# A change to a kernel

A Trainium2 kernel in raw Bass. Each change is traced through the code before it is run; then its result is given, and at the end why.

## The inputs

From the reference program:

~~~python
D_MODEL = 1024
BATCH = 1
SEQ = 256
DEPTH = 2
GRID_W = 64
CTX_LEN = 256
EPS = 1e-6
M_HEADS = 4
M_DH = D_MODEL // M_HEADS
M_WIDTH = M_HEADS * M_DH
M_CHUNK = 128
A_HEADS = 8
A_DH = D_MODEL // (2 * A_HEADS)
A_WIDTH = A_HEADS * 2 * A_DH
Q_BLOCK = 128
ROPE_BASE = 10000.0
H_WIDTH = D_MODEL
H_EMB = 33
H_FFN = 64
H_DECAY_MIN_PCT = 0.3
H_DECAY_MAX_PCT = 1.5
SHORT_CONV = 3
N_EXPERTS = 32
N_GROUPS = 4
TOPK_GROUPS = 1
TOP_K = 2
D_EXPERT = 512
MOE_BLOCK = 128
IN_SPLITS = (M_WIDTH, M_WIDTH, M_WIDTH, M_WIDTH, 4 * M_HEADS,
             A_WIDTH, A_WIDTH, A_WIDTH,
             H_WIDTH, H_WIDTH, H_WIDTH,
             3 * D_MODEL)
D_IN = sum(IN_SPLITS)
kernel_name = 'hybrid_mlstm_diffattn_hyena_moe_dit'
~~~

The reference program's inputs, by name, type and shape:

~~~text
x: float32 [1, 256, 1024]
c: float32 [1, 1024]
ctx: float32 [1, 256, 1024]
c_ctx: float32 [1024]
mod_w: float32 [2, 1024, 6144]
mod_b: float32 [2, 6144]
norm1_g: float32 [2, 1024]
norm2_g: float32 [2, 1024]
w_in: float32 [2, 1024, 13328]
merge_b: float32 [2, 3072]
m_conv_w: float32 [2, 3, 2048]
m_conv_b: float32 [2, 2048]
m_gate_b: float32 [2, 16]
m_norm_g: float32 [2, 256]
a_qnorm_g: float32 [2, 64]
a_knorm_g: float32 [2, 64]
a_lambda: float32 [2, 4, 64]
a_subln_g: float32 [2, 128]
h_conv_w: float32 [2, 3, 3072]
h_conv_b: float32 [2, 3072]
h_ffn_w1: float32 [2, 33, 64]
h_ffn_b1: float32 [2, 64]
h_ffn_w2: float32 [2, 64, 64]
h_ffn_b2: float32 [2, 64]
h_ffn_w3: float32 [2, 64, 2048]
h_freq: float32 [2, 64]
h_decay: float32 [2, 2048]
h_bias: float32 [2, 1024]
w_br_m: float32 [2, 1024, 1024]
w_br_a: float32 [2, 1024, 1024]
w_br_h: float32 [2, 1024, 1024]
w_out: float32 [2, 1024, 1024]
router_w: float32 [1024, 32]
router_b: float32 [32]
e_w1: float32 [2, 32, 1024, 512]
e_w3: float32 [2, 32, 1024, 512]
e_w2: float32 [2, 32, 512, 1024]
~~~

## The kernel

This version passes the check below. Parts that the changes do not touch are left out, as marked.

~~~python
import math
from contextlib import ExitStack, contextmanager
import numpy as np
import concourse.bass as bass
from concourse import mybir
P = 128
D = 1024
KC = D // P
SEQ = 256
NTOK = 2 * SEQ
DEPTH = 2
EPS = 1e-6
# ... lines 13 to 16 left out
H_EMB, H_FFN = 33, 64
# ... lines 18 to 29 left out
LN_EXP = "natural_log_exp_and_others"
C_N1, C_N2, C_MB = 0, 8, 16
C_MCW, C_MCB = 40, 88
C_HCW, C_HCB, C_HBIAS = 104, 176, 200
# ... lines 34 to 77 left out
        self.A = A
@contextmanager
def stage(nc, *names):
    sems = [nc.alloc_semaphore(name) for name in names]
    yield sems
    for s in sems:
        nc.sync.sem_clear(s)
# ... lines 85 to 90 stand in the diff
    return last
def halves(K, hi_kib, lo_kib, n, chunks):
    shape = lambda a: a.rearrange("p (k t) -> p k t", k=chunks)
# ... lines 94 to 98 left out
def split_accumulate(pe, out, lhs, rhs, n, before=None):
# ... lines 100 to 105 left out
        last = pe.matmul(out, l_hi, r_lo, start=False, stop=(k == n - 1))
# ... lines 107 to 124 left out
def load_first(sp, K):
# ... lines 126 to 131 left out
    K.first.issue(sp, 5, K.X[:, :, :], K.A["xT"])
# ... lines 133 to 137 left out
def load_constants(sp, K):
    constants = [(K.ident, K.A["d_ident"]), (K.group64, K.A["d_group64"]),
# ... lines 140 to 143 left out
def filter_consts(K, l):
    A = K.A
    return [(K.f(180, SEQ)[0:H_EMB, :], A["d_zT"]), (K.f(181, H_FFN)[0:H_EMB, :], A["d_fw1"][l]),
            (K.f(181.25, H_FFN)[0:H_FFN, :], A["d_fw2"][l]), (K.f(181.5, 2), A["d_negt"]),
            (K.f(182, 2 * D)[0:H_FFN, :], A["d_fw3"][l]), (K.f(190, 2 * D), A["d_delta"][l]),
            (K.dft, A["d_dft"])]
# ... lines 150 to 159 stand in the diff
        delta_step = 19 if first else 10
        total = K.ps[:, 7, :]
        rstd = K.f(198, NTOK)
        arg = K.f(120, SEQ)[0:H_FFN, :]
        turns_i = K.i(121, SEQ)[0:H_FFN, :]
        turns = K.f(122, SEQ)[0:H_FFN, :]
        hid = [K.f(123, SEQ)[0:H_FFN, :], K.f(124, SEQ)[0:H_FFN, :]]
        hid_all, w3_all = K.f(124, SEQ), K.f(182, 2 * D)
        fix = K.f(125, SEQ)[0:H_FFN, :]
        decay = [K.f(126, 512), K.f(128, 512)]
        taps = K.f(130, 2 * 2 * D).rearrange("p (t n) -> p t n", t=2)
        taps2 = K.f(146, 2 * 2 * D).rearrange("p (t n) -> p t n", t=2)
        sums = K.f(146, 2 * 2 * D).rearrange("p (t n) -> p t n", t=2)
# ... lines 173 to 178 left out
        def _(sp):
# ... lines 180 to 190 left out
            if not first:
                sp.wait_ge(consts_in, 16)
                sp.wait_ge(late_consts_in, 16)
        @block.tensor
        def _(pe):
# ... lines 196 to 204 left out
            else:
                pe.wait_ge(consts_in, 16)
# ... lines 207 to 210 left out
            else:
                for k in range(KC):
                    pe.wait_ge(x_squared, k + 1)
                    last = pe.matmul(total, K.ones, K.H[:, k, :], start=(k == 0), stop=(k == KC - 1))
                last.then_inc(x_summed, 1)
            pe.wait_ge(sin_done, 1)
            pe.matmul(K.ps[0:H_FFN, 1, 0:SEQ], w2, hid[0], start=True, stop=True).then_inc(layer_done, 1)
            if first:
                pe.wait_ge(ones_set, 2)
                for k in range(KC):
                    pe.wait_ge(x_squared, k + 1)
                    last = pe.matmul(total, K.ones, K.H[:, k, :], start=(k == 0), stop=(k == KC - 1))
                last.then_inc(x_summed, 1)
# ... lines 224 to 228 left out
            pe.wait_ge(padded, 2)
            for tt in range(2):
                for n in range(4):
# ... lines 232 to 234 left out
                    t, c = slice(tt * P, tt * P + P), slice(n * 512, n * 512 + 512)
                    pe.matmul(K.ps[:, 2 + q % 4, :], hid_all[:, t], w3_all[:, c], start=True, stop=True).then_inc(hidden, 1)
# ... lines 237 to 240 left out
            pe.wait_ge(acts, 4)
            for c in range(KC):
                for q in range(4):
                    last = pe.matmul(K.ps[:, 6 - c // 4, c % 4 * P:c % 4 * P + P], taps2[:, q // 2, (q % 2) * D + c * P:(q % 2) * D + c * P + P],
# ... lines 245 to 251 stand in the diff
                last = accumulate(pe, K.ps[:, bank, :], lambda t: K.dft[:, cs, t, ft * P:ft * P + P],
                                  lambda t: sums[:, t, cs * D + half * 512:cs * D + half * 512 + 512], 2)
                last.then_inc(spectra_done, 1)
        @block.vector
        def _(v):
            ch = Chain(v, chain)
            if first:
                v.memset(K.ones, 1.0).then_inc(ones_set, 1)
                v.memset(K.eps, EPS).then_inc(ones_set, 1)
# ... lines 261 to 266 left out
            v.memset(hid_all[H_FFN:, :], 0.0).then_inc(padded, 1)
            v.memset(w3_all[H_FFN:, :], 0.0).then_inc(padded, 1)
# ... lines 269 to 272 left out
            for i, b in enumerate((C_FB1, C_FB2)):
# ... lines 274 to 279 left out
                ch.then(v.tensor_copy(turns, turns_i))
                ch.wait()
                for part in (two_pi_hi, two_pi_lo):
                    ch.then(v.scalar_tensor_tensor(out=arg, in0=turns, scalar=-part, in1=arg, op0=ALU.mult, op1=ALU.add))
                    ch.wait()
                for op, bound, turn in ((ALU.is_gt, math.pi, -2 * math.pi), (ALU.is_lt, -math.pi, 2 * math.pi)):
                    ch.then(v.tensor_scalar(fix, arg, bound, turn, op, ALU.mult))
                    ch.wait()
                    ch.then(v.tensor_tensor(arg, arg, fix, ALU.add))
                    ch.wait()
# ... lines 290 to 308 stand in the diff
                v.tensor_tensor(taps[:, q // 4, (q % 4) * 512:(q % 4) * 512 + 512], K.ps[:, 2 + q % 4, :], decay[q % 2],
                                ALU.mult).then_inc(taps_made, 1)
            if first:
# ... lines 312 to 317 left out
                for s in range(2):
                    v.scalar_tensor_tensor(out=K.gain[:, 0, 0, :, s], in0=K.mod[:, SC1:SC1 + KC, s], scalar=1.0,
# ... lines 320 to 341 stand in the diff
            def square():
                for k in range(KC):
                    act.activation(K.H[:, k, :], K.X[:, k, :], ACT.Square).then_inc(x_squared, 1)
            if first:
                K.first.wait(act, 0)
                act.activation(th, cT, ACT.Tanh, scale=0.5).then_inc(tanh_done, 1)
            else:
                square()
            for i in range(2):
                act.wait_ge(sin_in, i + 1)
                act.activation(hid[i], arg, ACT.Sin).then_inc(sin_done, 1)
# ... lines 353 to 360 stand in the diff
            for q in range(8):
                if q >= 2:
                    act.wait_ge(taps_made, q - 1)
                act.activation(decay[q % 2], delta[:, (q % 4) * 512:(q % 4) * 512 + 512], ACT.Exp,
                               scale=neg_t[:, q // 4:q // 4 + 1]).then_inc(decay_done, 1)
            act.wait_ge(taps_made, 8)
            for q in range(4):
                act.activation(taps2[:, q // 2, (q % 2) * D:(q % 2) * D + D], taps[:, q // 2, (q % 2) * D:(q % 2) * D + D],
                               ACT.Square).then_inc(acts, 1)
            def shift(k):
                act.wait_ge(scaled, k + 1)
                for s in range(2):
                    t = slice(s * SEQ, s * SEQ + SEQ)
                    act.activation(raw[:, k, t], raw[:, k, t], ACT.Identity, scale=K.gain[:, l, 0, k, s:s + 1],
                                   bias=K.mod[:, 48 * l + SH1 + k, s:s + 1]).then_inc(h_done, 1)
                if k >= 1:
                    act.wait_ge(h_done, 2 * k)
                    round_off(act, K.Hhi[:, k - 1, :], raw[:, k - 1, :]).then_inc(h_rounded, 1)
# ... lines 379 to 385 stand in the diff
            round_off(act, K.Hhi[:, KC - 1, :], raw[:, KC - 1, :]).then_inc(h_rounded, 1)
            for q in range(8):
                cs, ft, half = q // 4, q // 2 % 2, q % 2
                bank = (0, 1, 2, 3, 4, 5, 7, 6)[q]
                act.wait_ge(spectra_done, q + 1)
                act.activation(K.spec[:, cs, ft, half * 512:half * 512 + 512], K.ps[:, bank, :], ACT.Copy).then_inc(copied, 1)
            act.wait_ge(copied, 8)
            act.wait_ge(h_rounded, KC)
def stage_hyena(nc, K, l):
    t0, ns = spans(l)
    nt = ns * SEQ
    names = ("tile_in0", "tile_in1", "tile_used", "projected", "centred", "convolved", "z_ready", "z_turned",
             "z_copied", "analysed", "mixed", "synthesised", "descaled", "unit_out", "chain", "w_rounded", "w_split")
    with stage(nc, *names) as (tile_in0, tile_in1, tile_used, projected, centred, convolved, z_ready, z_turned,
                               z_copied, analysed, mixed, synthesised, descaled, unit_out, chain, w_rounded,
# ... lines 401 to 431 left out
        def _(pe):
# ... lines 433 to 440 left out
            def turn(u, s):
                pe.wait_ge(z_ready, u + 1)
                pe.wait_ge(z_copied, u)
                for q in range(2 * ns):
                    last = pe.transpose(turned[:, q * P:q * P + P], z[s][:, q * P:q * P + P], K.ident)
                last.then_inc(z_turned, 1)
# ... lines 447 to 480 left out
        def _(act):
# ... lines 482 to 489 left out
            def unit(u, s, more=True):
                for j, out in enumerate((x0[s], x1, vv)):
# ... lines 492 to 497 left out
                    act.activation(out, projection(j, s), ACT.Identity, scale=K.cols[:, l, bass.ds(col, 1)],
                                   bias=K.cols[:, l, bass.ds(u + (C_HCB + 8 * j), 1)]).then_inc(centred, 1)
# ... lines 500 to 507 left out
                act.activation(yc, back, ACT.Copy, scale=K.rn[:, bass.ds(u, 1)]).then_inc(descaled, 1)
# ... lines 509 to 561 left out
def stage_merge(nc, K, l, branch, first):
    t0, ns = spans(l)
    nt = ns * SEQ
    order = {2: 0, 1: 1, 0: 2}[branch]
    with stage(nc, "tile_in0", "tile_in1", "cond_in", "cond_tanh", "cond_ready", "mod_in0", "mod_in1", "modulated", "mod_step", "first_rounded", "first_split", "w_rounded", "w_split", "y_rounded", "y_split", "projected", "tanh_done", "gated",
# ... lines 567 to 604 left out
        def _(pe):
            pe.sem_inc(merged, 2)
            def unit(u, s, split_now=False):
# ... lines 608 to 614 left out
                split_accumulate(pe, K.ps[:, 2 * s + 1, 0:nt], lambda k: (w_hi[:, k, 0:P], w_lo[:, k, 0:P]),
                                 lambda k: (y_hi[:, k, t0:], y_lo[:, k, t0:]), KC,
                                 (lambda k: pe.wait_ge(y_split, k + 1)) if split_now else None).then_inc(projected, 1)
# ... lines 618 to 623 left out
        def _(act):
# ... lines 625 to 630 left out
            for k in range(KC):
                round_off(act, y_hi[:, k, t0:], K.YB[:, k, t0:]).then_inc(y_rounded, 1)
            weights(1, 1)
            if mod_tiles:
                act.wait_ge(cond_in, 16)
                act.activation(cond_th, cond, ACT.Tanh, scale=0.5).then_inc(cond_tanh, 1)
            def unit(u, s, more=True):
                act.wait_ge(projected, u * 2 + 1)
                act.wait_ge(merged, u + 1)
                act.activation(th[s], K.ps[:, 2 * s, 0:nt], ACT.Tanh, scale=0.5,
                               bias=K.half_mb[:, l, bass.ds(u + 8 * branch, 1)]).then_inc(tanh_done, 1)
# ... lines 642 to 650 left out
        def _(v):
# ... lines 652 to 657 left out
            for k in range(KC):
                v.wait_ge(y_rounded, k + 1)
                remainder(v, y_lo[:, k, t0:], K.YB[:, k, t0:], y_hi[:, k, t0:]).then_inc(y_split, 1)
# ... lines 661 to 707 left out
def stage_out(nc, K, l):
    t0, ns = spans(l)
    nt = ns * SEQ
    with stage(nc, "tile_in0", "tile_in1", "projected", "added", "squared", "summed", "w_rounded", "w_split", "y_rounded",
               "y_split") as (tile_in0, tile_in1, projected, added, squared, summed, w_rounded, w_split, y_rounded,
# ... lines 713 to 727 left out
        def _(pe):
            pe.sem_inc(added, 4 * ns)
            for u in range(KC // 2):
# ... lines 731 to 733 left out
                for c in range(2):
                    pe.wait_ge(added, (u * 2 + c + 1) * ns)
                    split_accumulate(pe, K.ps[:, 2 * s + c, 0:nt],
                                     lambda k: (w_hi[:, k, c * P:c * P + P], w_lo[:, k, c * P:c * P + P]),
                                     lambda k: (y_hi[:, k, t0:], y_lo[:, k, t0:]), KC,
                                     (lambda k: pe.wait_ge(y_split, k + 1)) if u == c == 0 else None).then_inc(projected, 1)
# ... lines 740 to 744 left out
        def _(act):
# ... lines 746 to 752 left out
            for k in range(KC):
                round_off(act, y_hi[:, k, t0:], K.Y[:, k, t0:]).then_inc(y_rounded, 1)
            weights(1)
            for u in range(KC // 2):
                for c in range(2):
                    act.wait_ge(added, (u * 2 + c + 5) * ns)
                    act.activation(K.H[:, u * 2 + c, t0:], K.X[:, u * 2 + c, t0:], ACT.Square).then_inc(squared, 1)
# ... lines 760 to 763 left out
        def _(v):
# ... lines 765 to 768 left out
            for k in range(KC):
                v.wait_ge(y_rounded, k + 1)
                remainder(v, y_lo[:, k, t0:], K.Y[:, k, t0:], y_hi[:, k, t0:]).then_inc(y_split, 1)
# ... lines 772 to 785 left out
def stage_attention(nc, K, l):
    t0, ns = spans(l)
# ... lines 788 to 791 left out
    names = ("consts_in", "tile_in0", "tile_in1", "lam_step", "lam_sum", "q_projected", "k_projected", "v_projected",
             "squared", "v_copied", "summed", "rooted", "normed", "rotated", "roped", "scored", "maxed", "exped",
             "weighted", "turned", "copied", "mixed", "o_squared", "o_summed", "o_rooted", "unit_out", "chain", "acts",
             "q_split", "zeroed", "root_logs", "o_logs", "w_rounded", "w_split", "vt_copied", "v_turned")
    with stage(nc, *names) as (consts_in, tile_in0, tile_in1, lam_step, lam_sum, q_projected, k_projected, v_projected,
# ... lines 797 to 833 left out
        def _(pe):
# ... lines 835 to 883 left out
            def turn(u, n):
                pe.wait_ge(weighted, u * nq + n + 1)
                pe.wait_ge(copied, u * nq + n)
                for b in range(qtiles[n][1] // P):
                    last = pe.transpose(K.ps[:, 6, b * P:b * P + P], w[n % 2][:, b * P:b * P + P], K.ident)
                last.then_inc(turned, 1)
# ... lines 890 to 937 left out
        def _(act):
# ... lines 939 to 957 left out
            def exps(u, n):
# ... lines 959 to 961 left out
                for c in range(2):
                    last = act.activation(pr[n % 2][:, c, 0:keys], K.ps[:, 4 + c, 0:keys], ACT.Exp, scale=A_DH ** -0.5,
                                          bias=st[:, n, 0, c:c + 1], accum_out=st[:, n, 1, c:c + 1])
# ... lines 965 to 1114 left out
def stage_gates(nc, K, l):
    names = ("weights_in", "masks_in", "projected", "biased", "logged", "acts", "scanned", "turned", "spread", "copied",
             "w_rounded", "w_split")
    with stage(nc, *names) as (weights_in, masks_in, projected, biased, logged, acts, scanned, turned, spread,
# ... lines 1119 to 1125 left out
        B, A, M, E, zero = (K.f(114 + 2 * i, NTOK)[0:36, :] for i in range(5))
# ... lines 1127 to 1136 left out
        def _(pe):
# ... lines 1138 to 1141 left out
            pe.wait_ge(acts, 3)
# ... lines 1143 to 1147 left out
            for r in range(8):
                if r >= 4:
                    pe.wait_ge(copied, r - 3)
# ... lines 1151 to 1154 left out
        def _(act):
# ... lines 1156 to 1159 left out
            act.activation(mag[64:100, :], mag[64:100, :], ACT.Exp, scale=-1.0).then_inc(acts, 1)
            act.wait_ge(acts, 1)
            act.activation(mag[64:100, :], mag[64:100, :], ACT.Ln, bias=1.0).then_inc(acts, 1)
            act.wait_ge(scanned, 9)
            act.activation(E, E, ACT.Exp, scale=-1.0).then_inc(acts, 1)
            for r in range(8):
                act.wait_ge(spread, r + 1)
                act.activation(K.neg_m[:, r, :], K.ps[:, 2 + r % 4, :], ACT.Copy).then_inc(copied, 1)
            act.wait_ge(copied, 8)
        @block.vector
        def _(v):
# ... lines 1171 to 1182 left out
            v.wait_ge(acts, 2)
# ... lines 1184 to 1209 left out
def stage_mlstm(nc, K, l):
    t0, ns = spans(l)
# ... lines 1212 to 1216 left out
    with stage(nc, *names) as (raw_in0, raw_in1, w_rounded, w_split, qk_projected, centred, tapped, tanhed, qk_ready, v_projected,
# ... lines 1218 to 1250 left out
        def _(pe):
# ... lines 1252 to 1263 left out
            def project_vo(h):
                if h:
                    pe.wait_ge(normed, h * NO)
# ... lines 1267 to 1284 left out
            def mix(h):
                for n, (t, d) in enumerate(outs):
                    if n == 0:
                        pe.wait_ge(weighted, h * 8 + 8)
                    if n >= 4:
                        pe.wait_ge(normed, h * NO + (n - 3))
                    src = sources(t, d)
                    bank = K.ps[:, (7, 4, 5, 6)[n % 4], 0:257]
# ... lines 1293 to 1305 left out
        def _(act):
# ... lines 1307 to 1316 left out
            def prepare(h):
                def centre(j):
# ... lines 1319 to 1322 left out
                    act.activation(qk[j][:, j % 2, first[j]:], K.ps[:, j, first[j]:], ACT.Identity,
                                   scale=K.cols[:, l, bass.ds(col, 1)],
                                   bias=K.cols[:, l, bass.ds(h * 2 + (C_MCB + 8 * (j // 2) + j % 2), 1)]).then_inc(centred, 1)
                centre(0)
                weights_after(h, 0)
                for j in range(4):
# ... lines 1329 to 1333 left out
                    act.activation(th[:, first[j]:], qk[j][:, j % 2, first[j]:], ACT.Tanh, scale=0.5).then_inc(tanhed, 1)
            def values(h):
# ... lines 1336 to 1341 left out
                for c in range(2):
                    act.wait_ge(o_projected, h * 2 + (c + 1))
                    weights_after(h, 6 + c)
                    act.activation(K.og[:, bass.ds(h * 2 + c, 1), t0:].rearrange("p a t -> p (a t)"), K.ps[:, 6 + c, t0:],
                                   ACT.Tanh, scale=0.5).then_inc(o_tanhed, 1)
            def weights(h):
                for n in range(8):
# ... lines 1349 to 1359 left out
                    last.then_inc(exped, 1)
# ... lines 1361 to 1371 left out
        def _(v):
# ... lines 1373 to 1396 left out
            def weights(h):
# ... lines 1398 to 1414 left out
                for n in range(8):
# ... lines 1416 to 1422 left out
                    v.wait_ge(exped, h * 8 + (n + 1))
# ... lines 1424 to 1427 left out
            def outputs(h):
                for n, (t, d) in enumerate(outs):
                    bank = K.ps[:, (7, 4, 5, 6)[n % 4], 0:257]
# ... lines 1431 to 1438 left out
                    v.tensor_tensor(dn, bank[:, 256:257], dn, ALU.max).then_inc(den_step, 1)
                    v.wait_ge(den_step, c + 2)
                    v.reciprocal(den[:, 2 * (n % 2) + 1:2 * (n % 2) + 2], dn).then_inc(den_step, 1)
                    v.wait_ge(den_step, c + 3)
                    r = den[:, 2 * (n % 2) + 1:2 * (n % 2) + 2]
                    if d == 0:
                        v.tensor_scalar(hs, bank[:, 0:256], r, None, ALU.mult).then_inc(normed, 1)
                    else:
                        v.wait_ge(normed, h * NO + n)
                        v.scalar_tensor_tensor(out=hs, in0=bank[:, 0:256], scalar=r, in1=hs, op0=ALU.mult,
                                               op1=ALU.add).then_inc(normed, 1)
# ... lines 1450 to 1458 left out
            v.wait_ge(normed, M_HEADS * NO)
def stage_mlstm_out(nc, K, l):
    t0, ns = spans(l)
    tiles = list(range(4 - 2 * ns, 4))
    nt = len(tiles)
    with stage(nc, "squared", "rooted", "root_step", "scaled", "turned", "unit_out") as (
# ... lines 1465 to 1472 left out
        def _(act):
# ... lines 1474 to 1479 left out
            act.activation(sums, sums, ACT.Sqrt).then_inc(rooted, 1)
        @block.tensor
        def _(pe):
            for c in range(KC):
                pe.wait_ge(scaled, nt * (c // 2 + 1))
# ... lines 1485 to 1490 left out
        def _(v):
            v.wait_ge(squared, nt * M_HEADS)
            v.tensor_scalar(sums, sums, 1.0 / M_DH, EPS, ALU.mult, ALU.add).then_inc(root_step, 1)
            v.wait_ge(rooted, 1)
            v.reciprocal(sums, sums).then_inc(root_step, 1)
            v.wait_ge(root_step, 2)
            for h in range(M_HEADS):
                for i, t in enumerate(tiles):
                    v.tensor_scalar(K.hs[:, t, h, :], K.hs[:, t, h, :], sums[:, i, h:h + 1], None, ALU.mult).then_inc(scaled, 1)
# ... lines 1500 to 1509 left out
def expert_tiles(K, l, e, s):
    up = lambda kib: K.f(kib, KC * D_EXP).rearrange("p (k f) -> p k f", k=KC)
    down = lambda kib: K.f(kib, 4 * D).rearrange("p (f d) -> p f d", f=4)
# ... lines 1513 to 1515 left out
def stage_moe(nc, K, l):
    t0, ns = spans(l)
    nt = ns * SEQ
    T = nt // P
    A = TOP_K * nt
# ... lines 1521 to 1534 stand in the diff
                               tanh_done, gate_step, gated, g_turned, g_copied, down_done, stored, half_copied, summed,
                               padded, y_turned, combined, added, combine_step, chain):
        raw_in, w2_in = [raw_in0, raw_in1, raw_in2, raw_in3], [w2_in0, w2_in1]
# ... lines 1538 to 1553 left out
        def up_products(pe, s, bank):
            for i, w in enumerate((w1[s], w3[s])):
                for f in range(4):
                    last = accumulate(pe, K.ps[:, bank + i, f * S:f * S + S], lambda k: w[:, k, f * P:f * P + P], lambda k: xg[s][:, k, :], KC)
            return last
        def down_products(pe, s, bank):
            g = gg[s].rearrange("p (f t) -> p f t", f=4)
            for d in range(KC):
                last = accumulate(pe, K.ps[:, bank + d // 4, d % 4 * S:d % 4 * S + S], lambda f: w2[s][:, f, d * P:d * P + P],
                                  lambda f: g[:, f, :], 4)
            return last
        def outputs_of(bank):
            return K.ps[:, bank:bank + 2, 0:4 * S].rearrange("p b (k t) -> p b k t", k=4)
        with nc.Block() as block:
            sb3 = lambda kib, n=32: K.f(kib, T * n).rearrange("p (t e) -> p t e", e=n)
            total = K.ps[:, 4, t0:NTOK]
# ... lines 1570 to 1577 stand in the diff
            top8 = K.f(190, T * 4 * 8).rearrange("p (t g n) -> p t g n", g=4, n=8)
            g4 = K.f(190.5, T * 4).rearrange("p (t g) -> p t g", g=4)
            g4b = K.f(190.625, T * 4).rearrange("p (t g) -> p t g", g=4)
# ... lines 1581 to 1589 left out
            def _(sp):
                K.early.hand_over(sp, 3, consts_in)
                K.early.hand_over(sp, 0, raw_in0)
                for p in range(1, 4):
                    sp.sem_inc(raw_in[p], 16)
# ... lines 1595 to 1600 stand in the diff
                    for i in range(T):
# ... lines 1602 to 1616 stand in the diff
                        last = pe.matmul(K.ps[:, 3, i * 32:i * 32 + 32], K.before if j == i else K.ones, both[:, j, :],
# ... lines 1618 to 1640 stand in the diff
                        t = slice(s * SEQ, s * SEQ + SEQ)
                        act.activation(K.H[:, k, t], K.H[:, k, t], ACT.Identity, scale=K.gain[:, l, 1, k, s:s + 1],
# ... lines 1643 to 1650 stand in the diff
                    d, c = n % KC, n // KC
                    act.wait_ge(sorted_, n + 1)
                    act.activation(xs[:, d, c * 512:c * 512 + 512], K.ps[:, 4 + n % 4, :], ACT.Copy).then_inc(gathered, 1)
                act.wait_ge(gathered, KC * A // 512)
            @block.vector
            def _(v):
                ch = Chain(v, chain)
# ... lines 1658 to 1667 stand in the diff
                do(v.memset(xs[:, :, A:], 0.0))
                v.wait_ge(consts_in, 16)
                v.wait_ge(exped, 1)
                do(v.tensor_scalar(s_, s_, 1.0, None, ALU.add))
                do(v.reciprocal(s_, s_))
# ... lines 1673 to 1678 left out
                do(v.tensor_reduce(gmax, g4, AX.X, ALU.max))
# ... lines 1680 to 1684 left out
                do(v.tensor_reduce(gmax, g4, AX.X, ALU.max))
# ... lines 1686 to 1694 left out
                for j, o in enumerate((first, second)):
                    ch.then(v.tensor_tensor(o, io, i2[:, :, j:j + 1].to_broadcast([P, T, 32]), ALU.is_equal))
                ch.wait()
                v.tensor_tensor(both, first, second, ALU.add).then_inc(routed, 1)
                for j, o in enumerate((first, second)):
                    do(v.tensor_tensor(prod, o, s_, ALU.mult))
                    do(v.tensor_reduce(wsel[:, :, j:j + 1], prod, AX.X, ALU.add))
# ... lines 1702 to 1711 stand in the diff
                do(v.tensor_tensor(start, cum, cnt, ALU.subtract))
                do(v.tensor_tensor(destt, K.ps[:, 3, 0:T * 32].rearrange("p (t e) -> p t e", e=32),
                                   start.rearrange("p (a e) -> p a e", a=1).to_broadcast([P, T, 32]), ALU.add))
                for j, o in enumerate((first, second)):
                    do(v.tensor_tensor(prod, o, destt, ALU.mult))
                    do(v.tensor_reduce(dest[:, :, j:j + 1], prod, AX.X, ALU.add))
                for c in range(A // 512):
                    at = slice(c * 512, c * 512 + 512)
                    for i in range(T):
# ... lines 1721 to 1726 stand in the diff
                do(v.tensor_tensor_scan(cumb, nb, zero32, 0.0, ALU.add, ALU.add))
                do(v.tensor_tensor(ovr, cumb, nb, ALU.subtract))
                do(v.scalar_tensor_tensor(out=ovr, in0=ovr, scalar=-float(S), in1=start, op0=ALU.mult, op1=ALU.add))
                do(v.tensor_scalar(le, cumb, K.pidx, None, ALU.is_le))
                do(v.tensor_reduce(eb[:, 0:1], le, AX.X, ALU.add))
# ... lines 1732 to 1734 left out
                do(v.tensor_reduce(eb[:, 1:2], le, AX.X, ALU.add))
# ... lines 1736 to 1745 left out
                v.wait_ge(onehot, T * A // 512)
        with nc.Block() as block:
# ... lines 1748 to 1784 left out
            def _(act):
                n = number(act)
                with act.Fori(0, n_over) as b:
                    with act.If(n > b):
# ... lines 1789 to 1791 left out
                        act.activation(th[1], K.ps[:, 2, 0:4 * S], ACT.Tanh, scale=0.5).then_inc(o_tanh, 1)
                        act.wait_ge(o_down, b + 1)
                        act.activation(ys[:, :, bass.ds(r, S)].rearrange("p (b k) t -> p b k t", b=2), outputs_of(6), ACT.Copy).then_inc(o_out, 1)
        if ns == 2:
            with nc.Block() as block:
# ... lines 1797 to 1830 left out
                def _(pe):
# ... lines 1832 to 1844 left out
                    def turn(e):
                        pe.wait_ge(gated, e + 1)
                        for f in range(4):
                            last = pe.transpose(K.ps[:, 2, f * P:f * P + P], g[:, f * P:f * P + P], K.ident)
                        last.then_inc(g_turned, 1)
# ... lines 1850 to 1869 left out
                def _(act):
# ... lines 1871 to 1880 left out
                    def step(e, s, first=False, more=True):
# ... lines 1882 to 1885 left out
                        act.activation(tanh, K.ps[:, 0, :], ACT.Tanh, scale=0.5).then_inc(tanh_done, 1)
# ... lines 1887 to 1908 left out
                def _(v):
                    def rest(e, i):
                        v.wait_ge(w_rounded, e * GR + (i + 1))
                        v.tensor_tensor(w_lo[i % AHEAD], pair_of(i), w_hi[i % AHEAD].bitcast(F32), ALU.subtract).then_inc(w_split, 1)
# ... lines 1913 to 1937 left out
        else:
            with nc.Block() as block:
# ... lines 1940 to 1974 left out
                def _(pe):
# ... lines 1976 to 1988 left out
                    def turn(e):
                        pe.wait_ge(gated, e + 1)
                        for f in range(4):
                            last = pe.transpose(K.ps[:, 2, f * P:f * P + P], g[:, f * P:f * P + P], K.ident)
                        last.then_inc(g_turned, 1)
# ... lines 1994 to 2001 left out
                    pe.wait_ge(padded, 2)
# ... lines 2003 to 2014 left out
                def _(act):
# ... lines 2016 to 2025 left out
                    def step(e, s, first=False, more=True):
# ... lines 2027 to 2036 left out
                        act.activation(tanh, u[:, 0, :], ACT.Tanh, scale=0.5).then_inc(tanh_done, 1)
# ... lines 2038 to 2063 left out
                def _(v):
                    def rest(e, i):
                        v.wait_ge(w_rounded, e * GR + (i + 1))
                        v.tensor_tensor(w_lo[i], pair_of(i), w_hi[i].bitcast(F32), ALU.subtract).then_inc(w_split, 1)
# ... lines 2068 to 2091 left out
                    v.memset(gT, 0.0).then_inc(padded, 1)
                    v.memset(u_all, 0.0).then_inc(padded, 1)
                    v.wait_ge(padded, 2)
# ... lines 2095 to 2102 left out
        with nc.Block() as block:
# ... lines 2104 to 2116 left out
            def _(v):
                for c in range(SC):
                    v.tensor_scalar(slot_of[:, c:c + 1], K.pidx, float(c * P), None, ALU.add).then_inc(slots_ready, 1)
                for r, cols in enumerate((dest[:, :, 0:1], dest[:, :, 1:2], wsel[:, :, 0:1], wsel[:, :, 1:2])):
                    v.tensor_tensor(diag[:, r], K.ident.rearrange("p (a n) -> p a n", a=1).to_broadcast([P, T, P]), cols.to_broadcast([P, T, P]),
                                    ALU.mult).then_inc(diags, 1)
# ... lines 2123 to 2131 left out
                def place(c):
# ... lines 2133 to 2152 left out
            def _(pe):
# ... lines 2154 to 2156 left out
                def turn(c):
                    for hf in range(2):
                        n = 2 * c + hf
                        if n >= 2:
                            pe.wait_ge(y_split, n - 1)
                        for k in range(4):
                            last = pe.transpose(K.ps[:, n % 2, k * P:k * P + P], ys[:, 4 * hf + k, c * P:c * P + P], K.ident)
                        last.then_inc(y_turned, 1)
# ... lines 2165 to 2184 left out
            def _(act):
# ... lines 2186 to 2188 left out
                for n in range(2 * SC):
                    act.wait_ge(y_turned, n + 1)
                    act.wait_ge(w_ready, n // 2 + 1)
                    act.activation(y_hi[:, n // 2, n % 2 * 512:n % 2 * 512 + 512], K.ps[:, n % 2, :], ACT.Copy,
                                   scale=w_slot[:, n // 2:n // 2 + 1]).then_inc(y_rounded, 1)
# ... lines 2194 to 2199 left out
def build(nc, A):
    K = Core(A)
    with ExitStack() as ctx:
        sb = lambda n, s, d=F32: ctx.enter_context(nc.sbuf_tensor(n, s, d))
# ... lines 2204 to 2206 left out
        def place(kib, n):
# ... lines 2208 to 2214 left out
        K.f, K.r = place, rounded_at
        K.i = lambda kib, n: place(kib, n).bitcast(I32)
        K.ring = lambda s, n=3072: place(64 + 12 * s, n)
        chunked = lambda kib: K.f(kib, KC * NTOK).rearrange("p (k t) -> p k t", k=KC)
        K.X, K.H, K.Y, K.YB = chunked(0), chunked(16), chunked(32), chunked(48)
        K.dft = K.f(172, 4 * 2 * SEQ).rearrange("p (c t n) -> p c t n", c=4, t=2)
        K.spec = K.f(180, 2 * 2 * D).rearrange("p (c f n) -> p c f n", c=2, f=2)
        K.neg_m = K.f(132, 8 * NTOK).rearrange("p (r t) -> p r t", r=8)
        K.gate_cols = K.f(148, 2 * 4 * 36).rearrange("p (j t r) -> p j t r", j=2, t=4)
        K.masks = K.f(150, 2 * 2 * SEQ).rearrange("p (d b t) -> p d b t", d=2, b=2)
        K.hs = K.f(154, 4 * D).rearrange("p (t h c) -> p t h c", t=4, h=M_HEADS)
        K.og = K.YB
        K.Hhi, K.Hlo = (K.r(kib, KC * NTOK).rearrange("p (k t) -> p k t", k=KC) for kib in (16, 88))
        ident = sb("ident", [P, P]); K.ident = ident[:, :]
# ... lines 2229 to 2231 left out
        before = sb("before", [P, P]); K.before = before[:, :]
# ... lines 2233 to 2237 left out
        rn = sb("rn", [P, KC]); K.rn = rn[:, :]
        modb = sb("modb", [P, DEPTH * 48]); K.modb = modb[:, :]
        eps = sb("eps", [P, 1]); K.eps = eps[:, :]
# ... lines 2241 to 2244 left out
        ps = ctx.enter_context(nc.psum_tensor("ps", [P, 8, 512], F32))
        K.ps = ps[:, :, :]
        K.early = Early(nc, 4)
        K.first = Transfers(nc, "first_in", 10)
# ... lines 2249 to 2303 left out
    A = {"d_" + k: v for k, v in tables().items()}
# ... lines 2305 to 2359 left out
        A[name] = g[name].reshape(DEPTH, N_EXP, chunks, P, -1).transpose(0, 1, 3, 2, 4).reshape(DEPTH, N_EXP, P, -1)
# ... lines 2361 to 2374 left out
~~~

## The check

Each version is built for the chip and then run in the instruction-level simulator with its race detector on. The run must end, and the outputs must be finite and agree with the reference within bounds. A version can fail by a data race, a semaphore race, a deadlock, NaN or inf, wrong values, a read of memory that it has not written, or a refusal by the build. The simulator fills memory that was never written with NaN and refuses most reads of bytes that still belong to an earlier tile. The race detector takes semaphore waits and drains, with what follows from them, as order. Queue order serves between TensorE's matmuls and transposes, except in the row-tile case below; on another engine it does not order a compute instruction's write after an earlier compute instruction's read, whatever the distance. It also counts as data races, when nothing orders them, two engines on one PSUM bank and 32-partition quadrant, reads included; two matmuls from different row tiles of one tiling mode into one bank and quadrant; and two Pool instructions in which different Q7 cores both read or both write the same 16 partitions, the cores being counted from each operand's start partition. A wait on an engine's compute instruction covers its earlier compute instructions. Most reads of SBUF or PSUM bytes last written under another tensor's name are refused, padding included.

## Change 1, to the kernel above

~~~diff
--- before.py
+++ after.py
@@ -85,6 +85,9 @@
     nc.all_engine_barrier()
     for s in sems:
         nc.release_semaphore(s)
+def keep_busy(pe, K, bank, n):
+    for _ in range(n):
+        pe.matmul(K.ps[:, bank, :], K.ident, K.X[:, 0, :], start=True, stop=True)
 def accumulate(pe, out, lhs, rhs, n):
     for k in range(n):
         last = pe.matmul(out, lhs(k), rhs(k), start=(k == 0), stop=(k == n - 1))
@@ -150,10 +153,10 @@
 def stage_norm_filter(nc, K, l):
     first = l == 0
     names = ("consts_in", "late_consts_in", "ones_set", "tanh_done", "silu_done", "modulated", "mod_step", "layer_done", "sin_in", "sin_done", "decay_done", "taps_made", "taps_summed", "rn_step",
-             "spectra_done", "copied", "chain", "acts", "hidden", "padded", "x_squared", "x_summed", "meaned", "rooted", "rstd_done",
+             "spectra_done", "copied", "chain", "acts", "hidden", "padded", "x_squared", "x_summed", "rooted",
              "scaled", "h_done", "h_rounded", "h_split")
     with stage(nc, *names) as (consts_in, late_consts_in, ones_set, tanh_done, silu_done, modulated, mod_step, layer_done, sin_in, sin_done, decay_done, taps_made, taps_summed, rn_step,
-                               spectra_done, copied, chain, acts, hidden, padded, x_squared, x_summed, meaned, rooted, rstd_done,
+                               spectra_done, copied, chain, acts, hidden, padded, x_squared, x_summed, rooted,
                                scaled, h_done, h_rounded, h_split), nc.Block() as block:
         raw = K.YB
         zT, w1, w2, neg_t, w3, delta, _ = (dst for dst, _ in filter_consts(K, l))
@@ -245,7 +248,7 @@
                                      K.ones, start=(q == 0), stop=(q == 3))
             last.then_inc(taps_summed, 1)
             pe.wait_ge(rn_step, 5)
-            pe.wait_ge(meaned, 1)
+            pe.wait_ge(rooted, 1)
             for q in range(8):
                 cs, ft, half = q // 4, q // 2 % 2, q % 2
                 bank = (0, 1, 2, 3, 4, 5, 7, 6)[q]
@@ -290,19 +293,12 @@
                 v.tensor_scalar(arg, arg, 3.1415925, -3.1415925, ALU.min, ALU.max).then_inc(sin_in, 1)
                 if i == 0:
                     if not first:
-                        v.wait_ge(x_summed, 1)
-                        v.tensor_scalar(rstd, total, 1.0 / D, EPS, ALU.mult, ALU.add).then_inc(meaned, 1)
                         v.scalar_tensor_tensor(out=delta, in0=delta, scalar=-1.0, in1=delta, op0=ALU.mult, op1=ALU.max).then_inc(chain, 1)
                         ch.n += 1
                     v.wait_ge(sin_done, 1)
             if first:
                 K.first.wait(v, 7)
                 v.scalar_tensor_tensor(out=delta, in0=delta, scalar=-1.0, in1=delta, op0=ALU.mult, op1=ALU.max).then_inc(chain, 1)
-                v.wait_ge(x_summed, 1)
-                v.tensor_scalar(rstd, total, 1.0 / D, EPS, ALU.mult, ALU.add).then_inc(meaned, 1)
-            v.wait_ge(rooted, 1)
-            v.reciprocal(rstd, rstd).then_inc(rstd_done, 1)
-            v.wait_ge(rstd_done, 1)
             for q in range(8):
                 v.wait_ge(decay_done, q + 1)
                 v.wait_ge(hidden, q + 1)
@@ -320,22 +316,21 @@
                                            in1=K.cols[:, 0, C_N1:C_N1 + KC], op0=ALU.add, op1=ALU.mult).then_inc(mod_step, 1)
                 v.wait_ge(mod_step, 5)
                 v.wait_ge(ones_set, 2 + DEPTH)
+            v.wait_ge(rooted, 2)
             for k in range(KC):
                 v.tensor_tensor(raw[:, k, :], K.X[:, k, :], rstd, ALU.mult).then_inc(scaled, 1)
             v.wait_ge(taps_summed, 1)
             for i in range(2):
-                v.tensor_scalar(K.rn[:, 4 * i:4 * i + 4], K.ps[:, 6 - i, :].rearrange("p (c n) -> p c n", n=P)[:, :, 0], EPS, None,
-                                ALU.add).then_inc(rn_step, 1)
+                v.tensor_copy(K.rn[:, 4 * i:4 * i + 4], K.ps[:, 6 - i, :].rearrange("p (c n) -> p c n", n=P)[:, :, 0]).then_inc(rn_step, 1)
             v.memset(taps[0:1, 0, D:2 * D], 0.0).then_inc(rn_step, 1)
             v.wait_ge(rn_step, 3)
             v.tensor_tensor(sums[:, :, 0:D], taps[:, :, 0:D], taps[:, :, D:2 * D], ALU.add).then_inc(rn_step, 1)
             v.tensor_tensor(sums[:, :, D:2 * D], taps[:, :, 0:D], taps[:, :, D:2 * D], ALU.subtract).then_inc(rn_step, 1)
-            v.wait_ge(acts, 5)
-            v.reciprocal(K.rn, K.rn).then_inc(rn_step, 1)
+            v.wait_ge(acts, 6)
             for k in range(KC):
                 v.wait_ge(h_rounded, k + 1)
                 remainder(v, K.Hlo[:, k, :], raw[:, k, :], K.Hhi[:, k, :]).then_inc(h_split, 1)
-            v.wait_ge(rn_step, 6)
+            v.wait_ge(rn_step, 5)
             v.wait_ge(h_split, KC)
         @block.scalar
         def _(act):
@@ -353,8 +348,11 @@
                 if first and i == 0:
                     K.first.wait(act, 5)
                     square()
-            act.wait_ge(meaned, 1)
-            act.activation(rstd, rstd, ACT.Sqrt).then_inc(rooted, 1)
+            act.preload_act_table_set(LN_EXP)
+            act.wait_ge(x_summed, 1)
+            act.activation(rstd, total, ACT.Ln, scale=1.0 / D, bias=K.eps).then_inc(rooted, 1)
+            act.wait_ge(rooted, 1)
+            act.activation(rstd, rstd, ACT.Exp, scale=-0.5).then_inc(rooted, 1)
             if first:
                 K.first.wait(act, 9)
             act.wait_ge(chain, delta_step)
@@ -379,7 +377,9 @@
             for k in range(4):
                 shift(k)
             act.wait_ge(rn_step, 2)
-            act.activation(K.rn, K.rn, ACT.Sqrt).then_inc(acts, 1)
+            act.activation(K.rn, K.rn, ACT.Ln, bias=K.eps).then_inc(acts, 1)
+            act.wait_ge(acts, 5)
+            act.activation(K.rn, K.rn, ACT.Exp, scale=-0.5).then_inc(acts, 1)
             for k in range(4, KC):
                 shift(k)
             act.wait_ge(h_done, 2 * KC)
@@ -1521,14 +1521,14 @@
     SC = A // P
     S = SLOT if ns == 2 else SLOT // 2
     n_over = (A - 1) // S
-    names = ("meaned", "rooted", "rstd_done", "scaled", "normed", "h_split", "slots_ready", "rows_made", "rows_copied", "diags", "w_ready", "pt_ready", "y_rounded", "y_split", "consts_in", "w2_in0", "w2_in1", "logits", "exped", "routed", "counted", "h_turned",
+    names = ("rooted", "scaled", "normed", "h_split", "slots_ready", "rows_made", "rows_copied", "diags", "w_ready", "pt_ready", "y_rounded", "y_split", "consts_in", "w2_in0", "w2_in1", "logits", "exped", "routed", "counted", "h_turned",
              "h_copied", "onehot", "gathered", "sorted_", "starts_turned", "starts_ready",
              "o_in", "o_taken", "o_up", "o_tanh", "o_gated", "o_down", "o_out", "o_chain",
              "raw_in0", "raw_in1", "raw_in2", "raw_in3", "w_rounded", "w_split", "w_used", "x_rounded", "x_split",
              "tanh_done", "gate_step", "gated", "g_turned", "g_copied", "down_done", "stored", "half_copied", "summed",
              "padded",
              "y_turned", "combined", "added", "combine_step", "chain")
-    with stage(nc, *names) as (meaned, rooted, rstd_done, scaled, normed, h_split, slots_ready, rows_made, rows_copied, diags, w_ready, pt_ready, y_rounded, y_split, consts_in, w2_in0, w2_in1, logits, exped, routed, counted, h_turned,
+    with stage(nc, *names) as (rooted, scaled, normed, h_split, slots_ready, rows_made, rows_copied, diags, w_ready, pt_ready, y_rounded, y_split, consts_in, w2_in0, w2_in1, logits, exped, routed, counted, h_turned,
                                h_copied, onehot, gathered, sorted_, starts_turned, starts_ready,
                                o_in, o_taken, o_up, o_tanh, o_gated, o_down, o_out, o_chain,
                                raw_in0, raw_in1, raw_in2, raw_in3, w_rounded, w_split, w_used, x_rounded, x_split,
@@ -1570,8 +1570,10 @@
             rstd = K.f(198, NTOK)[:, t0:NTOK]
             h_hi, h_lo = (K.r(kib, T * D).rearrange("p (t d) -> p t d", t=T) for kib in (152, 70))
             oh = K.r(168, T * A).rearrange("p (t n) -> p t n", t=T)
-            turn_bank = lambda n: K.ps[:, n % 3, :]
-            place = lambda n: (n // 2, slice(n % 2 * 512, n % 2 * 512 + 512))
+            early_turns, late_turns = [*range(T, 2 * T)][:3] + [*range(T)], [*range(T, 2 * T)][3:]
+            turns = early_turns + late_turns
+            turn_bank = lambda n: K.ps[:, 4 + n if n < T else n - T, :]
+            place = lambda n: (n % T, slice(n // T * 512, n // T * 512 + 512))
             rw, rb, slot_iota = (dst for dst, _ in moe_consts(K, l))
             s_, sbias, s2, first, second, both = (sb3(185.5 + 0.5 * i) for i in range(1, 7))
             prod, destt = sb3(189), sb3(189.5)
@@ -1595,6 +1597,7 @@
                 K.early.hand_over(sp, 1, w2_in0)
             @block.tensor
             def _(pe):
+                keep_busy(pe, K, 3, 7 if ns == 2 else 4)
                 pe.wait_ge(consts_in, 16)
                 for k in range(KC):
                     pe.wait_ge(normed, (k + 1) * ns)
@@ -1602,15 +1605,16 @@
                         last = pe.matmul(K.ps[:, 4 + i, 0:32], K.H[:, k, t0 + i * P:t0 + i * P + P], rw[:, k, :],
                                          start=(k == 0), stop=(k == KC - 1))
                 last.then_inc(logits, 1)
-                for i in range(T):
-                    for hf in range(2):
-                        n = 2 * i + hf
-                        if n >= 3:
-                            pe.wait_ge(h_split, n - 2)
-                        for c in range(4):
-                            k = 4 * hf + c
-                            last = pe.transpose(turn_bank(n)[:, c * P:c * P + P], K.H[:, k, t0 + i * P:t0 + i * P + P], K.ident)
-                        last.then_inc(h_turned, 1)
+                def turn(n):
+                    i, hf = n % T, n // T
+                    for c in range(4):
+                        k = 4 * hf + c
+                        last = pe.transpose(turn_bank(n)[:, c * P:c * P + P], K.H[:, k, t0 + i * P:t0 + i * P + P], K.ident)
+                    last.then_inc(h_turned, 1)
+                for n in early_turns:
+                    if n == 0:
+                        pe.wait_ge(exped, 1)
+                    turn(n)
                 pe.wait_ge(routed, 1)
                 for i in range(T):
                     for j in range(i + 1):
@@ -1618,23 +1622,37 @@
                                          start=(j == 0), stop=(j == i))
                 last = accumulate(pe, K.ps[:, 3, T * 32:T * 32 + 32], lambda j: K.ones, lambda j: both[:, j, :], T)
                 last.then_inc(counted, 1)
+                def gather(n):
+                    d, c = n % KC, n // KC
+                    if n == 0:
+                        pe.wait_ge(h_split, T)
+                    if n == 4:
+                        pe.wait_ge(h_split, 2 * T)
+                    if n >= 4:
+                        pe.wait_ge(gathered, n - 3)
+                    for q in range(2 * T):
+                        if d == 0 and q % 2 == 0:
+                            pe.wait_ge(onehot, c * T + q // 2 + 1)
+                        last = pe.matmul(K.ps[:, 4 + n % 4, :], (h_hi, h_lo)[q % 2][:, q // 2, d * P:d * P + P],
+                                         oh[:, q // 2, c * 512:c * 512 + 512], start=(q == 0), stop=(q == 2 * T - 1))
+                    last.then_inc(sorted_, 1)
+                for n in range(KC):
+                    gather(n)
+                    if n == 0:
+                        for m in late_turns:
+                            turn(m)
                 pe.wait_ge(starts_ready, 1)
                 for j in range(2):
                     last = pe.transpose(K.ps[0:1, 0, 128 + j * P:256 + j * P], eb[:, j:j + 1], K.ident)
                 last.then_inc(starts_turned, 1)
-                pe.wait_ge(h_split, 2 * T)
-                for n in range(KC * A // 512):
-                    d, c = n % KC, n // KC
-                    if d == 0:
-                        pe.wait_ge(onehot, (c + 1) * T)
-                    if n >= 4:
-                        pe.wait_ge(gathered, n - 3)
-                    accumulate(pe, K.ps[:, 4 + n % 4, :], lambda q: (h_hi, h_lo)[q % 2][:, q // 2, d * P:d * P + P],
-                               lambda q: oh[:, q // 2, c * 512:c * 512 + 512], 2 * T).then_inc(sorted_, 1)
+                for n in range(KC, KC * A // 512):
+                    gather(n)
             @block.scalar
             def _(act):
-                act.wait_ge(meaned, 1)
-                act.activation(rstd, rstd, ACT.Sqrt).then_inc(rooted, 1)
+                act.preload_act_table_set(LN_EXP)
+                act.activation(rstd, total, ACT.Ln, scale=1.0 / D, bias=K.eps).then_inc(rooted, 1)
+                act.wait_ge(rooted, 1)
+                act.activation(rstd, rstd, ACT.Exp, scale=-0.5).then_inc(rooted, 1)
                 for k in range(KC):
                     act.wait_ge(scaled, k + 1)
                     for s in range(2 - ns, 2):
@@ -1643,8 +1661,8 @@
                                        bias=K.mod[:, 48 * l + SH2 + k, s:s + 1]).then_inc(normed, 1)
                 act.wait_ge(logits, 1)
                 act.activation(s_, K.ps[:, 4:4 + T, 0:32], ACT.Exp, scale=-1.0).then_inc(exped, 1)
-                for n in range(2 * T):
-                    act.wait_ge(h_turned, n + 1)
+                for m, n in enumerate(turns):
+                    act.wait_ge(h_turned, m + 1)
                     i, d = place(n)
                     act.activation(h_hi[:, i, d], turn_bank(n), ACT.Copy).then_inc(h_copied, 1)
                 for n in range(KC * A // 512):
@@ -1658,10 +1676,7 @@
                 def do(ins):
                     ch.then(ins)
                     ch.wait()
-                v.tensor_scalar(rstd, total, 1.0 / D, EPS, ALU.mult, ALU.add).then_inc(meaned, 1)
-                v.wait_ge(rooted, 1)
-                v.reciprocal(rstd, rstd).then_inc(rstd_done, 1)
-                v.wait_ge(rstd_done, 1)
+                v.wait_ge(rooted, 2)
                 for k in range(KC):
                     v.tensor_tensor(K.H[:, k, t0:], K.X[:, k, t0:], rstd, ALU.mult).then_inc(scaled, 1)
                 do(v.memset(zero32, 0.0))
@@ -1702,10 +1717,12 @@
                 do(v.tensor_tensor(wsum.rearrange("p (t a) -> p t a", a=1), wsel[:, :, 0:1], wsel[:, :, 1:2], ALU.add))
                 do(v.reciprocal(wsum, wsum))
                 do(v.tensor_tensor(wsel, wsel, wsum.rearrange("p (t a) -> p t a", a=1).to_broadcast([P, T, 2]), ALU.mult))
-                for n in range(2 * T):
-                    v.wait_ge(h_copied, n + 1)
+                def rest(n):
+                    v.wait_ge(h_copied, turns.index(n) + 1)
                     i, d = place(n)
                     remainder(v, h_lo[:, i, d], turn_bank(n), h_hi[:, i, d]).then_inc(h_split, 1)
+                for n in range(T):
+                    rest(n)
                 v.wait_ge(counted, 1)
                 do(v.tensor_copy(cnt, K.ps[:, 3, T * 32:T * 32 + 32]))
                 do(v.tensor_tensor_scan(cum, cnt, zero32, 0.0, ALU.add, ALU.add))
@@ -1721,6 +1738,9 @@
                         do(v.tensor_scalar(oh[:, i, at], slot_iota[:, at], dest[:, i, 0:1], None, ALU.is_equal))
                         v.scalar_tensor_tensor(out=oh[:, i, at], in0=slot_iota[:, at], scalar=dest[:, i, 1:2], in1=oh[:, i, at].bitcast(F32),
                                                op0=ALU.is_equal, op1=ALU.add).then_inc(onehot, 1)
+                    if c == 0:
+                        for n in range(T, 2 * T):
+                            rest(n)
                 do(v.tensor_scalar(nb, cnt, float(S), None, ALU.is_gt))
                 for j in range(2, -(-nt // S)):
                     do(v.scalar_tensor_tensor(out=nb, in0=cnt, scalar=float(S * j), in1=nb, op0=ALU.is_gt, op1=ALU.add))
~~~

### Trace

1. The hunks, in order.
   - `keep_busy` is added: fp32 matmuls of `K.ident` by `K.X[:, 0, :]` into one bank.
   - Norm-filter stage: `meaned` and `rstd_done` go. PE waits `rooted` 1 before the spectra. DVE loses the mean, reciprocal and EPS steps and waits `rooted` 2, `acts` 6 and `rn_step` 5. ACT computes `rstd` and `K.rn` by Ln then Exp.
   - MoE stage: the same semaphores go. `turn_bank` and `place` are renumbered, with `early_turns` and `late_turns`. `keep_busy` runs on bank 3. PE turns, gathers and `starts_turned` are reordered. ACT does Ln/Exp and copies in `turns` order. DVE splits `rest(n)` into two groups.

2. `rstd` in the norm-filter stage. ACT does `act.wait_ge(x_summed, 1)`, Ln from `total` (bank 7) with `bias=K.eps`, waits `rooted` 1, then Exp in place. DVE scales after `v.wait_ge(rooted, 2)`. Is `K.eps` written before layer 0's Ln? ACT has no printed wait on `ones_set`. PE, however, runs `pe.wait_ge(ones_set, 2)` before the `total` matmuls when `first`, and the eps memset is the second increment. So eps, then `ones_set`, then PE, then `x_summed`, then ACT: the order follows through PE. In layer 1 eps comes from an earlier stage.

3. Value: exp(-0.5·ln(sum/D + EPS)) equals 1/sqrt(mean + EPS). The Trainium skill's page on activation LUTs lists `natural_log_exp_and_others` as holding both exp and ln, and computes `func(scale * in + bias)`, so EPS lands after the 1/D scale. Operands are PSUM in, fp32 SBUF out, with a `[P, 1]` bias, all legal for ScalarE.

4. Bank 7 reuse. Its reader is now ACT. PE's spectra writes to bank 7 (q=6) stand after `pe.wait_ge(rooted, 1)`, which the Ln itself increments. The Exp touches only SBUF. Closed. `Hhi` shares bytes with `K.H` at 16 KiB: ACT rounds into it only after `x_summed` and `scaled`, so PE's reads of the squares are over.

5. Does the removed wait on `rooted` before the taps loop deadlock or expose anything? The taps loop uses `decay_done` and `hidden`, not `rstd`. ACT reaches the decays after Ln/Exp, which need `x_summed`. In layer 0 this needs `x_squared` 8, issued by ACT after the first Sin, and PE after the second-layer matmul. No DVE step is in that path beyond the sine inputs. `chain` counts are unchanged, as the deleted instructions incremented `meaned` and `rstd_done`.

6. `K.rn`. Two DVE copies make `rn_step` 2; memset 3; sums 4 and 5. PE's wait of 5 and the final wait of 5 both match; the old sixth increment was the reciprocal. On ACT, four squares give `acts` 4, Ln gives 5, `act.wait_ge(acts, 5)`, Exp gives 6, and DVE waits 6. Before Ln, ACT waits `rn_step` 2. DVE's later `h_rounded` waits need only ACT, which needs `scaled`, issued earlier. No cycle. Banks 5 and 6 are read by the copies before PE passes `rn_step` 5.

7. `keep_busy(pe, K, 3, ...)`. `K.X` is written by earlier stages and is only read in this block. Bank 3 is next written by PE itself, with `start=(j == 0)`. The skill's PSUM page says matmuls start and complete in program order, so those writes follow; `first_mm` then clears the old bits. No other engine touches bank 3 before `counted`.

8. Turn numbering with ns=2, T=4: early 4,5,6,0,1,2,3, late 7. Banks: 4→0, 5→1, 6→2, 7→3, 0..3→4..7. `place(n)` gives tile n%4, half n//4, agreeing with PE's `i, hf`. With T=2: order 2,3,0,1 on banks 0,1,4,5, late empty. Every turn has its own bank, so no bank wait between turns is needed.

9. Banks 4..7 hold logits. Turn 0 waits `exped` 1, the ACT read of `K.ps[:, 4:4 + T, 0:32]`; turns 1 to 3 follow on PE. `total` in bank 4 was read before `rooted`, hence before `normed` and the logits. ACT's `h_turned` m+1 follows PE's order; DVE's `turns.index(n) + 1` for n=0 is 4, n=3 is 7, n=4 is 1, n=7 is 8, all correct.

10. Gather trips. gather(0) waits `h_split` 4: DVE issues rest(0..3) first, so first halves (d=0..3) of `h_hi`/`h_lo` exist and banks 4..7 are read by both engines. `onehot` waits run 1..4. gather(4), d=4, bank 4, waits `h_split` 8 and `gathered` 1. gather(8) waits `onehot` 5..8; gather(15) waits `gathered` 12. At T=2, 8 gathers, `h_split` 2 then 4: also consistent.

11. Turn 7 writes bank 3 after gather(0). Could DVE still be reading counts there? `cnt` and `destt` are read before any `onehot` increment, and gather(0) waits for them. Can it deadlock? DVE's rest(7) needs `h_copied` 8, hence turn 7, hence gather(0), which needs `onehot` 4 and `h_split` 4, all issued before rest(4). ACT copies turn 7 before any gather copy, and DVE has rested 4..7 before PE passes gather(4). It runs.

12. `starts_turned` writes bank 0 (turn 4's). gather(4) with `h_split` 8 precedes it on PE, so both readers are done.

13. Early gathers now overlap DVE's second `rest` and the c=1 one-hots. `oh` columns 512..1023 are disjoint from those read for c=0, and `h_lo` second halves from d=0..3. The new overlap is ACT writing `xs` while DVE still uses its scratch. The definition of `xs` is left out; its tail is zeroed early and `h_lo` is read by all gathers, so it cannot share with those.

14. Final waits cover the last increments: `rooted` 2, `acts` 6, `h_split` 2T, `onehot`, `gathered`. The riskiest access is turn 7 into bank 3, closed by gather(0)'s `onehot` waits. No fault stands; the forecast is a pass, with the unprinted `xs` address as the residue.

Verdict before the run: it passes the check (chance of passing: 87 in 100).

### Result

The version passed the check. It also gave the right result on a Trainium2 chip.

## Why change 1 passed

A near version failed with a data race:

~~~text
PsumBankConflict: PSUM bank conflict (core 0): PE WRITE(ps) and the earlier DVE READ(ps) both use PSUM bank 5, partitions 0-31, and nothing orders them: the earlier instruction is DVE instruction #1146 and engine PE is only synchronized with DVE instructions through #1145.
Prior Instruction I-8265 : DVE TensorTensor wait:S[h_copied]>=5 out=[dt.float32r@rounded_70_4096_7787_set+512:[[4096, 128], [1, 512]]] in=[dt.float32@ps_set+2560:[[4096, 128], [1, 512]], dt.float32@rounded_152_4096_7407_set+512:[[4096, 128], [1, 512]]] op=AluOpType.subtract  update:S[h_split]++1
[cut]
~~~

From that version to this one (the hunks that bear on the fault; 4 others are left out):

~~~diff
--- before.py
+++ after.py
@@ -1571,5 +1571,7 @@
             h_hi, h_lo = (K.r(kib, T * D).rearrange("p (t d) -> p t d", t=T) for kib in (152, 70))
             oh = K.r(168, T * A).rearrange("p (t n) -> p t n", t=T)
-            turn_bank = lambda n: K.ps[:, (0, 1, 2, 4, 5, 6, 7)[n % 7], :]
+            early_turns, late_turns = [*range(T, 2 * T)][:3] + [*range(T)], [*range(T, 2 * T)][3:]
+            turns = early_turns + late_turns
+            turn_bank = lambda n: K.ps[:, 4 + n if n < T else n - T, :]
             place = lambda n: (n % T, slice(n // T * 512, n // T * 512 + 512))
             rw, rb, slot_iota = (dst for dst, _ in moe_consts(K, l))
@@ -1640,4 +1639,7 @@
                 for n in range(KC):
                     gather(n)
+                    if n == 0:
+                        for m in late_turns:
+                            turn(m)
                 pe.wait_ge(starts_ready, 1)
                 for j in range(2):
~~~

The change breaks most easily where a gather overwrites a PSUM bank that still holds a turn. `gather(n)` writes bank `4 + n % 4`. For n = 1 to 3 it waits for no further `h_split`, so the `pe.wait_ge(h_split, T)` in gather 0 must cover the turns in banks 4 to 7.

`K.ps[:, 4 + n if n < T else n - T, :]` makes that so. Only turns 0 to T-1 lie there, and `for n in range(T): rest(n)` reads them first. Each `rest` also waits for the ACT copy. The second halves use banks 0 to 3.

The near version used `(0, 1, 2, 4, 5, 6, 7)[n % 7]`, which put turn 4 in bank 5. The message's DVE #1146 waits `S[h_copied]>=5`, reads `ps_set+2560` (2560 / 512 = bank 5) and writes `h_lo` from column 512: that is `rest(4)`. It stands after the c = 0 one-hots, and PE was ordered only through #1145, likely the last of those. The unnamed PE write is likely `gather(1)`.

The rule comes from the message and from the Trainium skill's PSUM page: two engines on one bank and 32-partition quadrant need an order.

Turn 7 now goes to bank 3 after `gather(0)`. Its `onehot` waits follow DVE's bank 3 reads of `cnt` and `destt`.

The trace in hindsight. The forecast was right. Step 10 decided it: `h_split` 4 covers `rest(0..3)`, which empties banks 4 to 7. Its recounted numbers hold, as do the wait values in step 9.

Step 5 is false in "No DVE step is in that path beyond the sine inputs": in layer 0, PE also runs `pe.wait_ge(ones_set, 2)` before the `total` matmuls, and DVE's two memsets make those increments, as step 2 says.

Step 13 rested on the left-out definition of `xs`; its "cannot share" was inferred. The pass shows no simulator fault at that overlap. Step 7's source for `K.X` also rests on left-out stages.

To carry over. When PSUM tiles are renumbered and their evacuation is split into groups, check for each bank that the wait before its next writer covers the last read of the tile now in it, including later writers that add no wait of their own.
